# A change to a kernel

A Trainium2 kernel in raw Bass. Each change is traced through the code before it is run; then its result is given, and at the end why.

## The inputs

From the reference program:

~~~python
D_MODEL = 1024
BATCH = 1
SEQ = 128
DEPTH = 1
DEC_BATCH = 1
DEC_SEQ = 2048
PAST_LEN = 128
GRID_W = 64
D_HYENA = 512
D_RET = 512
N_RET_HEADS = 4
RET_HEAD_DIM = D_RET // N_RET_HEADS
RET_CHUNK = 128
SHORT_CONV = 3
FILTER_EMB = 33
FILTER_HIDDEN = 64
N_EXPERTS = 16
EC_CAPACITY_FACTOR = 2
D_EXPERT = 1024
ROPE_BASE = 10000.0
EPS = 1e-6
IN_COLS = 3 * D_HYENA + 4 * D_RET + 2 * D_MODEL
kernel_name = "hybrid_hyena_retention_ec_dit_step"
F32 = jnp.float32
~~~

The reference program's inputs, by name, type and shape:

~~~text
x_prompt: float32 [1, 128, 1024]
x_sample: float32 [1, 2048, 1024]
state_ret_fwd: float32 [1, 1, 4, 128, 128]
state_ret_bwd: float32 [1, 1, 4, 128, 128]
c: float32 [1, 1024]
c_ctx: float32 [1024]
w_mod: float32 [1, 1024, 6144]
b_mod: float32 [1, 6144]
norm1_g: float32 [1, 1024]
w_in: float32 [1, 1024, 5632]
hy_conv_w: float32 [1, 3, 1536]
hy_conv_b: float32 [1, 1536]
hy_f_w1: float32 [1, 33, 64]
hy_f_b1: float32 [1, 64]
hy_f_freq: float32 [1, 64]
hy_f_w2: float32 [1, 64, 64]
hy_f_b2: float32 [1, 64]
hy_f_w3: float32 [1, 64, 1024]
hy_decay: float32 [1, 1024]
hy_bias: float32 [1, 512]
ret_decay_fwd: float32 [1, 4]
ret_decay_bwd: float32 [1, 4]
ret_gn_g: float32 [1, 512]
w_hy_o: float32 [1, 512, 1024]
w_ret_o: float32 [1, 512, 1024]
w_out: float32 [1, 1024, 1024]
norm2_g: float32 [1, 1024]
w_router: float32 [1, 1024, 16]
w_e_gate: float32 [1, 16, 1024, 1024]
w_e_up: float32 [1, 16, 1024, 1024]
w_e_down: float32 [1, 16, 1024, 1024]
norm_f_g: float32 [1024]
~~~

## The kernel

This version passes the check below. Parts that the changes do not touch are left out, as marked.

~~~python
import numpy as np
import concourse.bass as bass
from concourse import mybir
from contextlib import ExitStack
F32 = mybir.dt.float32
I32 = mybir.dt.int32
BF16 = mybir.dt.bfloat16
F32R = mybir.dt.float32r
ALU = mybir.AluOpType
ACT = mybir.ActivationFunctionType
AX = mybir.AxisListType
P = 128
DM = 1024
KT = DM // P
LAT, CTX = 2048, 128
NLAT = LAT // P
NT = NLAT + 1
TOK = LAT + CTX
DH = 512
CB = DH // P
HEADS, HD = 4, 128
NE, CAP, CCAP = 16, 2 * LAT // 16, 2 * CTX // 16
FH = 64
N2, K1 = 32, 64
# ... lines 25 to 27 left out
class Steps:
    def __init__(self, sem, steps):
        self.sem = sem
        self.steps, self.k, self.next = list(steps), len(steps), 0
        assert len(set(self.steps)) == self.k
    def give(self, eng):
        eng.sem_inc(self.sem, 2 * self.k)
    def at(self, rnd, step):
        return (rnd + 2) * self.k + self.steps.index(step) + 1
    def inc(self, step):
        assert self.steps[self.next % self.k] == step, (self.steps[self.next % self.k], step)
        self.next += 1
        return self.sem, 1
# ... lines 41 to 54 left out
def makers(nc, ctx, s, phase):
    sb = lambda n, sh, dt=F32: ctx.enter_context(nc.sbuf_tensor(f"{phase}_{n}", sh, dt))
    pb = lambda n, sh: ctx.enter_context(nc.psum_tensor(f"{phase}_{n}", sh, F32))
    def sem(n):
        s["own"].append(s["stack"].enter_context(nc.semaphore(f"{phase}_{n}")))
        return s["own"][-1]
    return sb, pb, sem, lambda n, steps: Steps(sem(n), steps)
HAD = 16
def had(sp, *sems):
    for each in sems:
        for sem in each if isinstance(each, list) else [each]:
            sp.sem_inc(sem, HAD)
def retire(sp, s):
    for sem in s["last"]:
        sp.sem_clear(sem)
def take(v, k):
    return bass.ds(v, k)
def constants():
# ... lines 73 to 83 left out
    cf, ctf = position_features(np.arange(CTX, dtype=f8), CTX)
    cb, ctb = position_features(CTX - np.arange(CTX, dtype=f8), CTX)
    c["z"] = np.concatenate([np.concatenate([zf, cf], 1), np.concatenate([zb, cb], 1)], 0)
    negt = np.zeros((P, N2 + 2))
    negt[:64, :N2] = -tf.reshape(N2, K1).T
    negt[64:, :N2] = -tb.reshape(N2, K1).T
    negt[:, N2], negt[:, N2 + 1] = -ctf, -ctb
    c["negt"] = negt
    n1, k1 = np.arange(P)[:, None], np.arange(K1)[None, :]
    ph = -2 * np.pi * n1 * (k1 + 0.5) / P
    f1 = np.stack([np.cos(ph), np.sin(ph)], axis=2).reshape(P, P)
    f1[64:] *= -1.0
    c["f1"] = f1
    up = np.zeros((P, 2, P))
    up[:64, 0], up[64:, 1] = f1[:64], f1[:64]
    c["f1u"] = up.reshape(P, 2 * P)
    n2, k2 = np.arange(N2), np.arange(N2)
    tg = np.zeros((PAIRS, P, 448))
    for p in range(PAIRS):
        for b in range(2):
            kk = 2 * p + b
            ph = -2 * np.pi * (n2[:, None] * (kk + 0.5) / 4096 + n2[:, None] * k2[None, :] / N2)
            cs, sn = np.cos(ph), np.sin(ph)
            re = np.concatenate([cs, -sn], 0)
            im = np.concatenate([sn, cs], 0)
            rows = slice(64 * b, 64 * b + 64)
            for s, m in ((0, -im), (64, re), (128, re), (192, im), (256, im)):
                tg[p, rows, s + 32 * b:s + 32 * b + 32] = m
            ics, isn = cs.T, -sn.T
            tg[p, 32 * b:32 * b + 32, 320 + 64 * b:320 + 64 * b + 64] = np.concatenate([ics, isn], 1)
            tg[p, 64 + 32 * b:96 + 32 * b, 320 + 64 * b:320 + 64 * b + 64] = np.concatenate([-isn, ics], 1)
    c["tg"] = tg
    n1, k1 = np.arange(K1)[None, :], np.arange(K1)[:, None]
    ph = 2 * np.pi * n1 * (k1 + 0.5) / P
    c["f2"] = (np.stack([np.cos(ph), -np.sin(ph)], axis=1) * (2.0 / 4096)).reshape(P, K1)
    n, k = np.arange(256)[:, None], np.arange(P)[None, :]
    ph = -2 * np.pi * n * (k + 0.5) / 256
    cc = np.concatenate([np.cos(ph), np.sin(ph)], 1)
    cc[128:] *= -1.0
    c["cf"] = np.concatenate([cc[:128], cc[128:]], 1)
    ph = 2 * np.pi * np.arange(P)[None, :] * (np.arange(P)[:, None] + 0.5) / 256
    c["ci"] = np.concatenate([np.cos(ph), -np.sin(ph)], 1) * (2.0 / 256)
    inv = 10000.0 ** (-np.arange(32) / 32.0)
    pos = np.arange(LAT)
    ar, ac = (pos // GRID_W)[:, None] * inv, (pos % GRID_W)[:, None] * inv
    cos = np.concatenate([np.cos(ar), np.cos(ar), np.cos(ac), np.cos(ac)], 1)
    sin = np.concatenate([-np.sin(ar), np.sin(ar), -np.sin(ac), np.sin(ac)], 1)
    cos = np.concatenate([cos, np.ones((CTX, P))])
    sin = np.concatenate([sin, np.zeros((CTX, P))])
    c["rope"] = np.concatenate([cos, sin, cos * HD ** -0.5, sin * HD ** -0.5], 1).reshape(NT, P, 512)
    j, i = np.arange(P)[:, None], np.arange(P)[None, :]
    c["dist"] = np.concatenate([np.maximum(i - j, 0), np.maximum(j - i, 0),
                                np.broadcast_to(i + 1, (P, P)), np.broadcast_to(P - i, (P, P))], 1)
    c["expo"] = np.concatenate([P - 1 - j, j], 1)
# ... lines 138 to 143 stand in the diff
TWO_PI_A, TWO_PI_B = 6.28125, 1.93500518798828125e-3
# ... lines 145 to 158 stand in the diff
        w2 = sb("w2", [P, P])
        fcol = sb("fcol", [P, 3])
        fb = sb("fb", [P, 2])
        w3 = sb("w3", [P, DH])
        dec = sb("dec", [P, 3, DH])
        negt = sb("negt", [P, N2 + 2])
        bias0 = sb("bias0", [1, DH])
        f1 = sb("f1", [P, P])
        cf = sb("cf", [P, 512])
        arg = sb("arg", [P, TOK])
# ... lines 169 to 416 stand in the diff
                                       g1n[:].unsqueeze(2).broadcast_to([P, KT, 2]), ALU.add, ALU.mult)\
                 .then_inc(modr, 1)
def layout(x):
    c = np.ascontiguousarray
    o = {}
    o["xs"] = c(np.concatenate([x["x_sample"][0], x["x_prompt"][0]], 0).reshape(NT, P, DM))
    col = lambda v: c(v.reshape(-1, P).T)
    o["cond"] = c(np.stack([col(x["c"][0]), col(x["c_ctx"])], 2))
    o["w_mod"] = c(x["w_mod"][0].reshape(KT, P, 12, 512).transpose(2, 1, 0, 3))
    o["b_mod"] = c(x["b_mod"])
    o["norm1_g"] = col(x["norm1_g"][0])
    w = x["w_in"][0].reshape(KT, P, 5632)
    o["w_hy"] = c(w[:, :, :1536].reshape(KT, P, 3, CB, P).transpose(3, 1, 2, 0, 4))
    o["w_qkvg"] = c(w[:, :, 1536:3584].reshape(KT, P, 4, 512).transpose(2, 1, 0, 3))
    o["w_gates"] = c(w[:, :, 3584:].transpose(1, 0, 2))
    o["conv"] = c(np.concatenate([x["hy_conv_w"][0], x["hy_conv_b"]], 0).reshape(4, 3, CB, P).transpose(2, 3, 1, 0))
    o["f_w1"], o["f_w2"] = c(x["hy_f_w1"][0]), c(x["hy_f_w2"][0])
    o["f_col"] = c(np.tile(np.stack([x["hy_f_b1"][0], x["hy_f_freq"][0], x["hy_f_b2"][0]], 1), (2, 1)))
    o["f_w3"] = c(x["hy_f_w3"][0].reshape(FH, 2, DH).transpose(1, 0, 2).reshape(P, DH))
    o["decay"] = c(x["hy_decay"][0].reshape(2, DH))
    o["hy_bias"] = c(x["hy_bias"])
    o["ret_decay"] = c(np.concatenate([x["ret_decay_fwd"], x["ret_decay_bwd"]], 1))
    o["ret_gn_g"] = c(x["ret_gn_g"])
    o["state_f"] = c(x["state_ret_fwd"][0, 0].transpose(1, 0, 2).reshape(P, 512))
    o["state_b"] = c(x["state_ret_bwd"][0, 0].transpose(1, 0, 2).reshape(P, 512))
# ... lines 442 to 452 left out
    sb = lambda n, sh, dt=F32: ctx.enter_context(nc.sbuf_tensor(n, sh, dt))
# ... lines 454 to 460 left out
def log_decays_vector(v, lg, raw, tmp, done_a, done_v):
    a, y, w, r, e = (tmp[:, n, :] for n in range(5))
    v.scalar_tensor_tensor(a, raw[:], -1.0, raw[:], ALU.mult, ALU.max).then_inc(done_v, 1)
    v.wait_ge(done_a, 1)
    v.tensor_scalar(w, y, 1.0, None, ALU.add).then_inc(done_v, 1)
    v.wait_ge(done_a, 2)
    v.tensor_scalar(a, w, -1.0, 1e-30, ALU.add, ALU.max).then_inc(done_v, 1)
# ... lines 468 to 473 left out
    v.tensor_tensor(e, e, a, ALU.add).then_inc(done_v, 1)
# ... lines 475 to 477 left out
    v.scalar_tensor_tensor(lg[:], raw[:], 0.0, e, ALU.min, ALU.subtract).then_inc(done_v, 1)
def log_decays_scalar(act, tmp, done_a, done_v):
    a, y, w, r = (tmp[:, n, :] for n in range(4))
    act.wait_ge(done_v, 1)
    act.activation(y, a, ACT.Exp, scale=-1.0).then_inc(done_a, 1)
    act.wait_ge(done_v, 2)
    act.activation(r, w, ACT.Ln).then_inc(done_a, 1)
def phase_tokens(nc, d, s):
    with ExitStack() as ctx:
        sb, pb, sem, counted = makers(nc, ctx, s, "tokens")
# ... lines 488 to 509 left out
        raw = sb("raw", [P, 8])
# ... lines 511 to 514 left out
        dec = sb("dec", [P, 8])
# ... lines 516 to 522 left out
        PIECES = [(n, k) for n in range(4) for k in range(0, KT, 2)]
# ... lines 524 to 527 left out
        vst = [sem(f"st_v{h}") for h in range(2)]
        sst = [sem(f"st_state{h}") for h in range(2)]
        kst = [sem(f"st_kvb{h}") for h in range(2)]
# ... lines 531 to 535 left out
        PB = counted("pe_back", ["q", "k", "v", "g", "qkT", "kvf", "kvb"])
# ... lines 537 to 541 left out
        with nc.Block() as block:
            @block.sync
            def _(sp):
                had(sp, hst, qst, vst, kst, sst)
                sp.dma_start(raw[:], d["ret_decay"].partition_broadcast(P)).then_inc(ldc, 16)
                sp.dma_start(expo[:], d["expo"]).then_inc(ldc, 16)
                sp.dma_start(gn[:], d["ret_gn_g"].partition_broadcast(P)).then_inc(ldc, 16)
# ... lines 549 to 556 left out
                def stores(t, h, more):
# ... lines 558 to 563 left out
                    if not context:
                        sp.wait_ge(VB.sem, VB.at(t - 1, "s3"))
                        sp.dma_start(d["state"][take(t, 1)], state[:, h, :]).then_inc(sst[h], 16)
# ... lines 567 to 569 left out
                    sp.dma_start(d["v"][take(t, 1)], vs[:, h, :]).then_inc(vst[h], 16)
                    sp.wait_ge(GB.sem, GB.at(t, "gs"))
                    sp.dma_start(d["gs"][take(t, 1)], gs[:, h, :]).then_inc(vst[h], 16)
# ... lines 573 to 575 left out
                    if context:
                        sp.dma_start(d["new_b"].rearrange("e p c -> p e c"),
                                     kvb[:, h, :].rearrange("p (e c) -> p e c", e=HEADS)).then_inc(kst[h], 16)
# ... lines 579 to 581 left out
                    else:
                        sp.dma_start(d["kvb"][take(t, 1)], kvb[:, h, :]).then_inc(kst[h], 16)
# ... lines 584 to 598 left out
                for h in range(2):
                    rounds = (NT + 1 - h) // 2
                    sp.wait_ge(qst[h], 16 * rounds + HAD)
                    sp.wait_ge(vst[h], 32 * rounds + HAD)
                    sp.wait_ge(kst[h], 16 * rounds + HAD)
                    sp.wait_ge(sst[h], 16 * (NLAT // 2) + HAD)
                sp.wait_ge(hst, 16 * NT + HAD)
# ... lines 606 to 608 left out
            def _(pe):
# ... lines 610 to 631 left out
                def back_2(t, h):
# ... lines 633 to 642 left out
                    for n, name in enumerate(("kvf", "kvb")):
                        pe.wait_ge(GB.sem, GB.at(t, ("vzf", "vzb")[n]))
                        pe.wait_ge(AB.sem, AB.at(t, ("v", "silu")[n]))
# ... lines 646 to 661 left out
            def _(act):
# ... lines 663 to 669 left out
                act.activation(dec[:], lg[:], ACT.Exp, scale=float(P)).then_inc(cs, 1)
                act.wait_ge(cs, 4)
                def front(t, h, cond, k):
# ... lines 673 to 678 left out
                    act.activation(rstd[:, h:h + 1], ssq[:, h:h + 1], ACT.Sqrt, bias=eps[:]).then_inc(*AF.inc("sqrt"))
                    act.wait_ge(VF.sem, VF.at(t, "rstd"))
                    act.activation(xn[:], x[:, h, :], ACT.Copy, scale=rstd[:, h:h + 1]).then_inc(*AF.inc("xn"))
                    act.wait_ge(PF.sem, PF.at(t, "xT"))
                    act.wait_ge(hst, 16 * t + HAD)
                    act.wait_ge(VF.sem, VF.at(t - 1, "low"))
                    for m in range(KT // 2):
                        act.activation(hT[:, m, :], tp[:, P * m:P * m + P], ACT.Identity,
                                       bias=s["shift1"][:, m, cond:cond + 1], scale=s["scale1"][:, m, cond:cond + 1])\
# ... lines 688 to 691 left out
                    act.activation(hh[:, h].rearrange("p a b -> p (a b)"), hT[:].rearrange("p a b -> p (a b)"),
                                   ACT.Copy).then_inc(*AF.inc("high"))
                def back_1(t, h, k):
                    act.wait_ge(PB.sem, PB.at(t, "v"))
                    act.wait_ge(vst[h], 32 * k + HAD)
                    act.wait_ge(GB.sem, GB.at(t - 2, "vzb"))
                    act.activation(vs[:, h, :], pq[2][:], ACT.Copy).then_inc(*AB.inc("v"))
                    act.wait_ge(PB.sem, PB.at(t, "g"))
                    act.activation(gs[:, h, :], pq[3][:], ACT.Silu).then_inc(*AB.inc("silu"))
                    act.wait_ge(PB.sem, PB.at(t, "qkT"))
                    act.wait_ge(qst[h], 16 * k + HAD)
                    for n, name in enumerate(("qT", "kT")):
                        act.activation(qkT[:, h, n, :], qt[n][:], ACT.Copy).then_inc(*AB.inc(name))
                    act.wait_ge(PB.sem, PB.at(t, "kvb"))
                    act.wait_ge(kst[h], 16 * k + HAD)
                    act.activation(kvb[:, h, :], pq[3][:], ACT.Copy).then_inc(*AB.inc("kvb"))
# ... lines 708 to 722 left out
            def _(v):
# ... lines 724 to 729 left out
                def front(t, h, cond, k):
                    v.wait_ge(PF.sem, PF.at(t, "xT"))
                    v.wait_ge(hst, 16 * t + HAD)
                    v.wait_ge(AF.sem, AF.at(t - 1, "high"))
                    for m in range(KT // 2, KT):
                        v.tensor_scalar(hT[:, m, :], tp[:, P * m:P * m + P], s["scale1"][:, m, cond:cond + 1],
                                        s["shift1"][:, m, cond:cond + 1], ALU.mult, ALU.add).then_inc(*VF.inc(f"h{m}"))
# ... lines 737 to 745 left out
                def turn(t, h, k, n, name):
# ... lines 747 to 755 left out
                    part = lambda a: a.rearrange("p (e g u c) -> p e g u c", e=HEADS, g=2, u=2)
                    sin = rope[:, h, 2 * n + 1, :].rearrange("p (g u c) -> p g u c", g=2, u=2)
# ... lines 758 to 766 left out
                def back_2(t, h, k):
# ... lines 768 to 771 left out
                    for e in range(HEADS):
                        cut = slice(P * e, P * e + P)
# ... lines 774 to 811 left out
                    g.wait_ge(AB.sem, AB.at(t, "silu"))
# ... lines 813 to 821 left out
def phase_hyena_in(nc, d, s):
    GR = N2 // 4
    with ExitStack() as ctx:
        sb, pb, sem, counted = makers(nc, ctx, s, "hyin")
        hh = sb("hT_high", [P, KT, TOK], F32R)
        hl = sb("hT_low", [P, KT, TOK], F32R)
        raw = sb("w_hy", [P, KT, P])
# ... lines 829 to 834 left out
        f1 = sb("f1u", [P, 2 * P])
# ... lines 836 to 840 left out
        PIECES = [(b, HALF * g) for b in range(len(SPANS)) for g in range(2)]
# ... lines 842 to 850 left out
        wld = sem("ld_why")
# ... lines 852 to 860 left out
        PS = counted("pe_hy", sum(zs, []) + tail)
        AS = counted("act_hy", sum([zs[m] + [f"c{m}"] for m in range(3)], []) + [f"S{g}" for g in range(GR)])
        VS = counted("dve_hy", ["a0", "b0", "a1", "b1", "ul", "u"] + [f"T{g}" for g in range(GR)] + ["TC", "a2", "b2"])
        with nc.Block() as block:
# ... lines 865 to 870 left out
                    sp.wait_ge(VW.sem, VW.at(i, f"w{m - 1}") if m else VW.at(i - 1, "w2"))
# ... lines 872 to 943 left out
            def _(act):
# ... lines 945 to 953 left out
                def block_of(i):
                    for m in range(3):
# ... lines 956 to 970 left out
                        act.activation(c[:, m % 2, 1:ZW - 1], z[:, 1:ZW - 1], ACT.Identity,
                                       bias=conv[:, take(i, 1), m, 3], scale=conv[:, take(i, 1), m, 1])\
# ... lines 973 to 979 left out
                for m in range(len(PIECES)):
                    act.wait_ge(hld[m % 4], 16 * (m // 4 + 1))
                    src, at = piece(m)
# ... lines 983 to 988 left out
            def _(v):
# ... lines 990 to 1030 left out
                for m in range(len(PIECES)):
                    v.wait_ge(h_act, m + 1)
                    src, at = piece(m)
# ... lines 1034 to 1040 left out
def phase_spectrum(nc, d, s):
    SL = 4
    LOOP = PAIRS - SL
    with ExitStack() as ctx:
        sb, pb, sem, counted = makers(nc, ctx, s, "spectrum")
# ... lines 1046 to 1056 left out
        ld = [sem(f"ld_pair{n}") for n in range(SL)]
        st = [sem(f"st_pair{n}") for n in range(2)]
        PS = counted("pe_sp", ["kr", "ki", "u1", "u2"])
        PB = counted("pe_sp_back", ["q"])
        AS = counted("act_sp", ["kr", "ki"])
# ... lines 1062 to 1074 left out
        with nc.Block() as block:
            @block.sync
            def _(sp):
# ... lines 1078 to 1082 left out
                def store(t, m):
                    sp.wait_ge(AB.sem, AB.at(t, "q"))
                    sp.dma_start(pairs("qspec")[take(t, 1)], q[:, m % 2]).then_inc(st[m % 2], 16)
# ... lines 1086 to 1158 left out
def phase_hyena_out(nc, d, s):
    with ExitStack() as ctx:
        sb, pb, sem, counted = makers(nc, ctx, s, "hyout")
# ... lines 1162 to 1167 left out
        cf = sb("cfx", [P, 512])
# ... lines 1169 to 1172 left out
        py = pb("py", [P, 4, 512])
        pc = pb("pc", [P, 3, 512])
        ldc, stc = sem("ld_c4"), sem("st_c4")
        ld = [sem(f"ld_q{h}") for h in range(2)]
        st = [sem(f"st_y{h}") for h in range(2)]
        cpe, cdv = sem("ctx_pe"), sem("ctx_dve")
        PS = counted("pe_out", [f"y{g}" for g in range(4)])
        VS = counted("dve_out", [f"y{g}" for g in range(4)])
        with nc.Block() as block:
            @block.sync
            def _(sp):
# ... lines 1184 to 1191 left out
                def store(i, h):
                    sp.wait_ge(VS.sem, VS.at(i, "y3"))
                    sp.dma_start(d["yhy"][:, take(i, 1), 0:LAT], y[:, h, :]).then_inc(st[h], 16)
# ... lines 1195 to 1252 left out
def phase_retention(nc, d, s):
    SL = 4
    LOOP = 12
    with ExitStack() as ctx:
        sb, pb, sem, counted = makers(nc, ctx, s, "retention")
# ... lines 1258 to 1268 left out
        raw = sb("raw5", [P, 8])
        lg = sb("lg5", [P, 8])
        dec = sb("dec5", [P, 8])
# ... lines 1272 to 1277 left out
        on = sb("on", [P, 2, 512])
# ... lines 1279 to 1284 left out
        ld = [sem(f"ld_chunk{m}") for m in range(SL)]
# ... lines 1286 to 1298 left out
        def chunk(r):
            return NLAT if isinstance(r, int) and r == NLAT else r * -1 + (NLAT - 1)
# ... lines 1301 to 1306 left out
        with nc.Block() as block:
# ... lines 1308 to 1336 left out
            def _(pe):
# ... lines 1338 to 1341 left out
                def scores(r, m, k):
# ... lines 1343 to 1345 left out
                    for e in range(HEADS):
                        cut = slice(P * e, P * e + P)
                        mm = pe.matmul(pS[:, m % 2, cut], qkT[:, m, 1, cut], qkT[:, m, 0, cut], start=True, stop=True)
                    mm.then_inc(*PF.inc("s"))
                def outputs(r, m):
# ... lines 1351 to 1357 left out
                    for e in range(HEADS):
                        cut = slice(P * e, P * e + P)
# ... lines 1360 to 1365 left out
                def turn(r, h):
                    pe.wait_ge(VB.sem, VB.at(r, "y"))
                    pe.wait_ge(AY.sem, AY.at(r - 2, "yT"))
                    for e in range(HEADS):
                        cut = slice(P * e, P * e + P)
# ... lines 1371 to 1388 left out
            def _(act):
# ... lines 1390 to 1395 left out
                for n in range(2):
                    for e in range(HEADS):
                        act.activation(xi[:, n, e, :], dist[:, 2 + n, :], ACT.Exp,
                                       scale=lg[:, 4 * n + e:4 * n + e + 1]).then_inc(cs, 1)
# ... lines 1400 to 1496 left out
                    g.wait_ge(GB.sem, GB.at(r, "decay"))
# ... lines 1498 to 1507 left out
def phase_merge(nc, d, s):
    HC = KT // 2
    ROUNDS = 2 * len(SPANS)
    with ExitStack() as ctx:
        sb, pb, sem, counted = makers(nc, ctx, s, "merge")
        raw = sb("w_gates", [P, KT, 2, P])
# ... lines 1514 to 1522 left out
        part = sb("part", [P, 2, 512])
        m = sb("m6", [P, 2, 512])
        pg = pb("pg", [P, 2, 2, 512])
        py = pb("py6", [P, 2, 2, 512])
        gld = sem("ld_gates")
        wld = [sem(f"ld_wy{c}") for c in range(HC)]
# ... lines 1529 to 1533 left out
        PS = counted("pe_merge", [f"{n}{c}" for c in range(HC) for n in names])
        AH = counted("act_split", [f"h{q}" for q in range(KT)])
        VH = counted("dve_split", [f"h{q}" for q in range(KT)])
        AS = counted("act_merge", [f"{n}{c}" for c in range(HC) for n in names[:2]])
# ... lines 1538 to 1695 left out
ROW = DM + NE
def phase_out(nc, d, s):
    LOOP = NLAT - 2
    with ExitStack() as ctx:
        sb, pb, sem, counted = makers(nc, ctx, s, "out")
# ... lines 1701 to 1705 left out
        scale = sb("scale2", [P, 2, DM])
# ... lines 1707 to 1714 left out
        row = sb("row", [P, 2, ROW])
# ... lines 1716 to 1725 left out
        PIECES = [(512 * j, k) for j in range(2) for k in range(0, KT, 2)]
        wld = [sem(f"ld_wout{j}") for j in range(len(PIECES))]
        w_act, w_dve = sem("w_high_ready"), sem("w_split")
        mld = [sem(f"ld_m{h}") for h in range(2)]
        ld = [sem(f"ld_t{h}") for h in range(2)]
# ... lines 1731 to 1734 left out
        PB, PR = counted("pe_turn", ["hT"]), counted("pe_router", ["r"])
# ... lines 1736 to 1738 left out
        VR = counted("dve_router", ["mx", "rs", "aff", "row"])
# ... lines 1740 to 1760 left out
                    sp.wait_ge(VR.sem, VR.at(t, "row"))
# ... lines 1762 to 1935 left out
CTX_LO = CAP + 2 * CCAP
HID = CTX_LO + CCAP + CAP
# ... lines 1938 to 1940 left out
        sb, pb, sem, counted = makers(nc, ctx, s, "experts")
# ... lines 1942 to 1945 left out
        raw = sb("w_down_row", [P, DM])
# ... lines 1947 to 1952 left out
        met = sb("met", [P, 2], I32)
# ... lines 1954 to 1966 left out
        hid = sb("hid", [P, KT, HID], F32R)
# ... lines 1968 to 1976 left out
        pi = pb("pi9", [P, 512])
# ... lines 1978 to 2003 left out
        VM = counted("dve_below", [f"m{n}" for n in range(NLAT)] + ["mc"])
# ... lines 2005 to 2199 left out
                    v.tensor_tensor(met[:], pi[:, 0:2], caps[:], ALU.is_ge).then_inc(*RB.inc("met"))
                    v.wait_ge(RB.sem, RB.at(i, "met"))
# ... lines 2202 to 2230 left out
                v.tensor_tensor(tie[:], tie[:], over[:], ALU.add).then_inc(*R1.inc("sel"))
# ... lines 2232 to 2349 left out
        sb, pb, sem, counted = makers(nc, ctx, s, "final")
# ... lines 2351 to 2357 left out
        ld = [sem(f"ld_f{m}") for m in range(SL)]
        st = [sem(f"st_f{m}") for m in range(SL)]
        AS = counted("act_final", ["sq", "std"])
# ... lines 2361 to 2372 left out
                def store(t, m):
                    at = t * P if isinstance(t, int) else sp.snap(t * P)
                    sp.wait_ge(VS.sem, VS.at(t, "y"))
                    sp.dma_start(d["y_sample"][take(at, P), :], y[:, m]).then_inc(st[m], 16)
# ... lines 2377 to 2450 left out
~~~

## The check

Each version is built for the chip and then run in the instruction-level simulator with its race detector on. The run must end, and the outputs must be finite and agree with the reference within bounds. A version can fail by a data race, a semaphore race, a deadlock, NaN or inf, wrong values, a read of memory that it has not written, or a refusal by the build. The simulator fills memory that was never written with NaN and refuses most reads of bytes that still belong to an earlier tile. The race detector takes semaphore waits and drains, with what follows from them, as order. Queue order serves between TensorE's matmuls and transposes, except in the row-tile case below; on another engine it does not order a compute instruction's write after an earlier compute instruction's read, whatever the distance. It also counts as data races, when nothing orders them, two engines on one PSUM bank and 32-partition quadrant, reads included; two matmuls from different row tiles of one tiling mode into one bank and quadrant; and two Pool instructions in which different Q7 cores both read or both write the same 16 partitions, the cores being counted from each operand's start partition. A wait on an engine's compute instruction covers its earlier compute instructions. Most reads of SBUF or PSUM bytes last written under another tensor's name are refused, padding included.

## Change 1, to the kernel above

~~~diff
--- before.py
+++ after.py
@@ -138,6 +138,7 @@
     q = np.arange(P)
     c["seg"] = np.concatenate([(q[:, None] // 8 == q[None, :] // 8), (q[:, None] // 8 == q[None, :] // 8) &
                                (q[:, None] < q[None, :])], 1)
+    c["sel"] = (q[:, None] % 32 == np.arange(2)[None, :])
     c["caps"] = np.broadcast_to(np.array([CAP, CCAP]), (P, 2))
     c["slot"] = np.broadcast_to(np.arange(CAP), (P, CAP))
     return {k: np.ascontiguousarray(v, dtype=np.float32) for k, v in c.items()}
@@ -145,14 +146,17 @@
 TWO_PI_C = 2 * np.pi - TWO_PI_A - TWO_PI_B
 ROUND = 1.5 * 2.0 ** 23
 def phase_filters(nc, d, s):
-    CH = 12
+    CH, WB = 12, 3
+    CHUNKS = [(512 * b, min(512, TOK - 512 * b)) for b in range(5)]
     with ExitStack() as ctx:
         sb, pb, sem, counted = makers(nc, ctx, s, "filters")
-        wm = sb("wm", [P, 2, KT, 512])
+        wm = sb("wm", [P, WB, KT, 512])
         cond = sb("cond", [P, KT, 2])
-        scond = sb("scond", [P, KT, 2])
+        scond = sb("scond", [P, KT, 32])
+        sel = sb("sel", [P, 2])
         bmod = sb("bmod", [2, 6 * DM])
         g1n = sb("g1n", [P, KT])
+        parts = sb("parts", [P, 2, 512])
         mrow = sb("mrow", [2, 6 * DM])
         zt = sb("zt", [66, TOK])
         w1 = sb("w1", [66, P])
@@ -169,248 +173,274 @@
         rnd = sb("rnd", [P, TOK])
         hid1 = sb("hid1", [P, TOK])
         hid2 = sb("hid2", [P, N2 + 2, P])
-        hs = sb("hs", [P, 2, P])
-        env = sb("env", [P, 2, DH])
+        env = sb("env", [P, 3, DH])
         taps = sb("taps", [P, 2, DH])
-        spec = sb("spec", [P, 2, DH])
+        spec = sb("spec", [P, 2, 4, DH])
+        cspec = sb("cspec", [P, 2, DH])
         pa = pb("pa", [P, 5, 512])
         pm = pb("pm", [P, 2, 512])
-        pmt = pb("pmt", [P, P])
-        ld, lc = sem("ld_filter"), sem("ld_cond")
-        wld = [sem("wmod0"), sem("wmod1")]
-        silu, bar, modpe, modcol, modt, modr = (sem(x) for x in
-                                                ("silu_c", "clear", "mod_pe", "mod_col", "mod_t", "mod_r"))
-        sin_pe, sin_act, sin_dve = sem("sin_pe"), sem("sin_act"), sem("sin_dve")
-        wfree = sem("wmod_used")
-        ast = counted("act_taps", ["hid", "env"])
-        pst = counted("pe_taps", ["taps", "spec"])
-        vst = counted("dve_taps", ["taps", "spec"])
-        sst = [sem("spec_out0"), sem("spec_out1")]
+        pmt = pb("pmt", [P, 512])
+        lc, lz, ld = sem("ld_cond"), sem("ld_layer1"), sem("ld_filter")
+        wld = [sem(f"wmod{j}") for j in range(WB)]
+        silu, bar = sem("silu_c"), sem("clear")
+        modt, modr = sem("mod_t"), sem("mod_r")
+        PL = counted("pe_layer", ["z"])
+        AA, AL = counted("act_arg", ["arg"]), counted("act_sin", ["sin"])
+        VL = counted("dve_layer", ["r", "q", "a", "b", "c", "m"])
+        PM, VM = counted("pe_mod", ["parts"]), counted("dve_mod", ["parts"])
+        PR, VR = counted("pe_mod_row", ["row"]), counted("dve_mod_row", ["row"])
+        PT, PS = counted("pe_taps", ["taps"]), counted("pe_spec", ["spec"])
+        AE, AS = counted("act_env", ["env"]), counted("act_spec", ["spec"])
+        VT = counted("dve_taps", ["raw", "taps"])
+        kst = [sem(f"st_kspec{h}") for h in range(2)]
         outs = sem("mod_out")
-        cspec = sem("ctx_spec")
-        AHEAD = 4
-        def groups(eng, taps, chunk):
-            taps(0)
-            with eng.Fori(0, (CH - AHEAD) // 2, 1) as i:
-                for h in range(2):
-                    taps(i * 2 + (h + 1))
-                    chunk(i * 2 + (AHEAD + h), h)
-            with eng.Fori(CH - AHEAD + 1, N2 // 2, 1) as i:
-                taps(i)
+        cleared = sem("taps_cleared")
+        def mod_after(t):
+            return 4 + t // 3 if t % 3 == 2 and t // 3 < CH - 4 else None
         with nc.Block() as block:
             @block.sync
             def _(sp):
-                had(sp, modcol, sst)
+                had(sp, kst)
+                sp.dma_start(zt[:], d["z"]).then_inc(lz, 16)
+                sp.dma_start(fcol[:], d["f_col"]).then_inc(lz, 16)
+                sp.wait_ge(bar, 2)
+                for h, (r1, r2) in enumerate(((0, 0), (33, 64))):
+                    sp.dma_start(w1[r1:r1 + 33, 64 * h:64 * h + 64], d["f_w1"]).then_inc(lz, 16)
+                    sp.dma_start(w2[r2:r2 + 64, 64 * h:64 * h + 64], d["f_w2"]).then_inc(lz, 16)
                 sp.dma_start(cond[:], d["cond"]).then_inc(lc, 16)
+                sp.dma_start(sel[:], d["sel"]).then_inc(lc, 16)
+                for h in range(2):
+                    sp.dma_start(wm[:, h], d["w_mod"][h]).then_inc(wld[h], 16)
+                for dst, src in ((w3, "f_w3"), (negt, "negt"), (f1, "f1"), (cf, "cf"), (bias0, "hy_bias")):
+                    sp.dma_start(dst[:], d[src]).then_inc(ld, 16)
+                for h in range(2):
+                    sp.dma_start(dec[64 * h:64 * h + 64, 0, :], d["decay"][h:h + 1, :].partition_broadcast(64)).then_inc(ld, 16)
+                for n in range(2):
+                    sp.dma_start(dec[:, n + 1, :], d["decay"][n:n + 1, :].partition_broadcast(P)).then_inc(ld, 16)
                 sp.dma_start(bmod[:], d["b_mod"].partition_broadcast(2)).then_inc(lc, 16)
                 sp.dma_start(g1n[:], d["norm1_g"]).then_inc(lc, 16)
                 sp.dma_start(s["ident"][:], d["ident"]).then_inc(lc, 16)
-                for dst, src in ((zt, "z"), (w1, "f_w1"), (w2, "f_w2"), (fcol, "f_col"), (w3, "f_w3"),
-                                 (negt, "negt"), (f1, "f1"), (cf, "cf")):
-                    if src in ("f_w1", "f_w2"):
-                        continue
-                    sp.dma_start(dst[:], d[src]).then_inc(ld, 16)
-                sp.dma_start(bias0[:], d["hy_bias"]).then_inc(ld, 16)
-                sp.wait_ge(bar, 3)
-                for h, (r1, r2) in enumerate(((0, 0), (33, 64))):
-                    sp.dma_start(w1[r1:r1 + 33, 64 * h:64 * h + 64], d["f_w1"]).then_inc(ld, 16)
-                    sp.dma_start(w2[r2:r2 + 64, 64 * h:64 * h + 64], d["f_w2"]).then_inc(ld, 16)
-                for n, (lo, hi) in enumerate(((0, 64), (0, 128), (0, 128))):
-                    if n == 0:
-                        for h in range(2):
-                            sp.dma_start(dec[64 * h:64 * h + 64, 0, :],
-                                         d["decay"][h:h + 1, :].partition_broadcast(64)).then_inc(ld, 16)
-                    else:
-                        sp.dma_start(dec[:, n, :], d["decay"][n - 1:n, :].partition_broadcast(P)).then_inc(ld, 16)
+                def chunk(t):
+                    if t >= WB:
+                        sp.wait_ge(PM.sem, PM.at(t - WB, "parts"))
+                    sp.dma_start(wm[:, t % WB], d["w_mod"][t]).then_inc(wld[t % WB], 16)
+                for t in range(2, 4 + WB):
+                    chunk(t)
+                for t in range(N2):
+                    m = mod_after(t)
+                    if m is not None and m + WB < CH:
+                        chunk(m + WB)
+                    if t % 4 == 3:
+                        sp.wait_ge(AS.sem, AS.at(t, "spec"))
+                        sp.dma_start(d["kspec"][:, t - 3:t + 1, :], spec[:, t // 4 % 2]).then_inc(kst[t // 4 % 2], 16)
+                sp.wait_ge(VR.sem, VR.at(CH - 1, "row"))
+                sp.dma_start(d["mod"], mrow[:]).then_inc(outs, 16)
+                sp.wait_ge(AS.sem, AS.at(N2 + 1, "spec"))
+                sp.dma_start(d["cspec"].rearrange("a p c -> p a c"), cspec[:]).then_inc(outs, 16)
                 for h in range(2):
-                    sp.dma_start(wm[:, h], d["w_mod"][h:h + 1]).then_inc(wld[h], 16)
-                def chunk(t, h):
-                    sp.wait_ge(wfree, t + -1)
-                    sp.dma_start(wm[:, h], d["w_mod"][take(t, 1)]).then_inc(wld[h], 16)
-                def store(i):
-                    for h in range(2):
-                        t = i * 2 + h
-                        sp.wait_ge(vst.sem, vst.at(t, "spec"))
-                        sp.dma_start(d["kspec"][:, take(t, 1), :], spec[:, h, :]).then_inc(sst[h], 16)
-                for t in range(2, AHEAD + 2):
-                    chunk(t, t % 2)
-                store(0)
-                with sp.Fori(0, (CH - AHEAD) // 2 - 1, 1) as i:
-                    for h in range(2):
-                        store(i * 2 + (h + 1))
-                        chunk(i * 2 + (AHEAD + 2 + h), h)
-                with sp.Fori(CH - AHEAD - 1, N2 // 2, 1) as i:
-                    store(i)
-                sp.wait_ge(cspec, 2)
-                sp.dma_start(d["cspec"].rearrange("a p c -> p a c"), spec[:]).then_inc(outs, 16)
-                sp.wait_ge(modcol, CH + HAD)
-                sp.dma_start(d["mod"], mrow[:]).then_inc(outs, 16)
+                    sp.wait_ge(kst[h], 16 * 4 + HAD)
                 sp.wait_ge(outs, 32)
                 retire(sp, s)
             @block.tensor
             def _(pe):
-                pst.give(pe)
-                pe.wait_ge(ld, 16 * 15)
+                for steps in (PL, PM, PR, PT, PS):
+                    steps.give(pe)
+                def layer(n, w, src):
+                    b = n % 5
+                    at, m = CHUNKS[b]
+                    if n >= 5:
+                        pe.wait_ge(AL.sem, AL.at(n - 5, "sin"))
+                    pe.matmul(pa[:, b, 0:m], w[:], src[:, at:at + m], start=True, stop=True).then_inc(*PL.inc("z"))
+                def mod_parts(t):
+                    pe.wait_ge(wld[t % WB], 16 * (t // WB + 1))
+                    pe.wait_ge(VM.sem, VM.at(t - 2, "parts"))
+                    for k in range(KT):
+                        g = 32 * (k % 4)
+                        mm = pe.matmul(pm[g:g + 32, t % 2, :], scond[:, k, :], wm[:, t % WB, k, :],
+                                       start=(k < 4), stop=(k >= 4))
+                    mm.then_inc(*PM.inc("parts"))
+                def mod_row(t):
+                    pe.wait_ge(VM.sem, VM.at(t, "parts"))
+                    pe.wait_ge(VR.sem, VR.at(t - 1, "row"))
+                    pe.matmul(pmt[0:2, :], sel[:], parts[:, t % 2, :], start=True, stop=True).then_inc(*PR.inc("row"))
+                def taps_mm(t):
+                    pe.wait_ge(AL.sem, AL.at(5 + min(t // 8, 4), "sin"))
+                    if t in (0, N2 + 1):
+                        pe.wait_ge(cleared, 2)
+                    pe.wait_ge(VT.sem, VT.at(t - 2, "taps"))
+                    pe.matmul(pa[:, t % 2, :], hid2[:, t, :], w3[:], start=True, stop=True).then_inc(*PT.inc("taps"))
+                def spec_mm(t):
+                    pe.wait_ge(VT.sem, VT.at(t, "taps"))
+                    pe.wait_ge(AS.sem, AS.at(t - 2, "spec"))
+                    if t == 0:
+                        pe.wait_ge(AA.sem, AA.at(8, "arg"))
+                    pe.matmul(pa[:, 2 + t % 2, :], f1[:], taps[:, t % 2, :], start=True, stop=True)\
+                      .then_inc(*PS.inc("spec"))
+                pe.wait_ge(lz, 16 * 6)
                 for b in range(5):
-                    n = min(512, TOK - 512 * b)
-                    mm = pe.matmul(pa[:, b, 0:n], w1[:], zt[:, 512 * b:512 * b + n], start=True, stop=True)
-                mm.then_inc(sin_pe, 1)
-                def mod(t, h, after=True):
-                    pe.wait_ge(wld[h], (t // 2) * 16 + 16 if isinstance(t, int) else (t - h) * 8 + 16)
-                    if after:
-                        pe.wait_ge(modcol, t + (HAD - 1))
-                    for k in range(KT):
-                        mm = pe.matmul(pm[0:2, h, :], scond[:, k, :], wm[:, h, k, :],
-                                       start=(k == 0), stop=(k == KT - 1))
-                    mm.then_inc(wfree, 1)
+                    layer(b, w1, zt)
                 pe.wait_ge(silu, 1)
+                pe.wait_ge(lc, 16 * 5)
                 for t in range(2):
-                    mod(t, t % 2, False)
-                pe.wait_ge(sin_act, 2)
+                    mod_parts(t)
+                    if t:
+                        mod_row(t - 1)
+                mod_row(1)
                 for b in range(5):
-                    n = min(512, TOK - 512 * b)
-                    mm = pe.matmul(pa[:, b, 0:n], w2[:], hid1[:, 512 * b:512 * b + n], start=True, stop=True)
-                mm.then_inc(sin_pe, 1)
-                def taps_mm(t, h):
-                    pe.wait_ge(ast.sem, ast.at(t, "hid"))
-                    pe.wait_ge(vst.sem, vst.at(t - 2, "taps"))
-                    pe.matmul(pa[:, h, :], hs[:, h, :], w3[:], start=True, stop=True).then_inc(*pst.inc("taps"))
-                def spec_mm(t, h):
-                    pe.wait_ge(vst.sem, vst.at(t, "taps"))
-                    pe.wait_ge(vst.sem, vst.at(t - 2, "spec"))
-                    pe.matmul(pa[:, 2 + h, :], f1[:], taps[:, h, :], start=True, stop=True)\
-                      .then_inc(*pst.inc("spec"))
-                def pair(i):
+                    layer(5 + b, w2, hid1)
+                for t in range(2, 4):
+                    mod_parts(t)
+                    mod_row(t)
+                pe.wait_ge(ld, 16 * 9)
+                taps_mm(0)
+                for t in range(N2):
+                    taps_mm(t + 1)
+                    spec_mm(t)
+                    if t and mod_after(t - 1) is not None:
+                        mod_row(mod_after(t - 1))
+                    if mod_after(t) is not None:
+                        mod_parts(mod_after(t))
+                taps_mm(N2 + 1)
+                for r in range(2):
+                    pe.wait_ge(AS.sem, AS.at(N2 - 2 + r, "spec"))
+                    pe.wait_ge(VT.sem, VT.at(N2 + 1, "taps"))
                     for h in range(2):
-                        taps_mm(i * 2 + h, h)
-                        spec_mm(i * 2 + h, h)
-                for t in range(2, AHEAD):
-                    mod(t, t % 2)
-                groups(pe, pair, mod)
-                for h in range(2):
-                    pe.wait_ge(ast.sem, ast.at(N2 + h, "hid"))
-                    pe.wait_ge(vst.sem, vst.at(N2 + h - 2, "taps"))
-                    pe.matmul(pa[:, h, :], hs[:, h, :], w3[:], start=True, stop=True).then_inc(*pst.inc("taps"))
-                    pe.wait_ge(vst.sem, vst.at(N2 + h - 2, "spec"))
-                    pe.wait_ge(vst.sem, vst.at(N2 + h, "taps"))
-                    for r in range(2):
                         mm = pe.matmul(pa[:, 2 + r, :], cf[:, 256 * h + P * r:256 * h + P * r + P], taps[:, h, :],
                                        start=(h == 0), stop=(h == 1))
-                    mm.then_inc(*pst.inc("spec"))
-                pe.wait_ge(modcol, CH + HAD)
+                    mm.then_inc(*PS.inc("spec"))
+                pe.wait_ge(VR.sem, VR.at(CH - 1, "row"))
                 for m in range(2 * KT):
                     mm = pe.transpose(pmt[:, 2 * m:2 * m + 2], mrow[:, P * m:P * m + P], s["ident"][0:2, 0:2])
                 mm.then_inc(modt, 1)
             @block.scalar
             def _(act):
-                ast.give(act)
-                act.wait_ge(lc, 64)
-                act.activation(scond[:], cond[:], ACT.Silu).then_inc(silu, 1)
-                act.wait_ge(bar, 4)
-                for layer in range(2):
-                    act.wait_ge(sin_pe, layer + 1)
-                    act.activation(arg[:], pa[:].rearrange("p a b -> p (a b)")[:, 0:TOK], ACT.Identity,
-                                   bias=fb[:, layer:layer + 1], scale=fcol[:, 1:2]).then_inc(sin_act, 1)
-                    act.wait_ge(sin_dve, 5 * (layer + 1))
-                    if layer == 0:
-                        act.activation(hid1[:], arg[:], ACT.Sin).then_inc(sin_act, 1)
+                for steps in (AA, AL, AE, AS):
+                    steps.give(act)
+                act.wait_ge(lc, 32)
+                act.wait_ge(bar, 3)
+                act.activation(scond[:, :, 0:2], cond[:], ACT.Silu).then_inc(silu, 1)
+                act.wait_ge(bar, 5)
+                def argument(n):
+                    b, layer = n % 5, n // 5
+                    at, m = CHUNKS[b]
+                    act.wait_ge(PL.sem, PL.at(n, "z"))
+                    if n >= 5:
+                        act.wait_ge(AL.sem, AL.at(n - 5, "sin"))
+                    act.activation(arg[:, at:at + m], pa[:, b, 0:m], ACT.Identity,
+                                   bias=fb[:, layer:layer + 1], scale=fcol[:, 1:2]).then_inc(*AA.inc("arg"))
+                def sine(n):
+                    b = n % 5
+                    at, m = CHUNKS[b]
+                    act.wait_ge(VL.sem, VL.at(n, "m"))
+                    if n < 5:
+                        act.activation(hid1[:, at:at + m], arg[:, at:at + m], ACT.Sin).then_inc(*AL.inc("sin"))
+                        return
+                    for h in range(2):
+                        rows = slice(64 * h, 64 * h + 64)
+                        if b < 4:
+                            to = hid2[rows, 8 * b:8 * b + 8, 64 * h:64 * h + 64]
+                            mm = act.activation(to, arg[rows, at:at + m].rearrange("p (a b) -> p a b", b=K1), ACT.Sin)
+                        else:
+                            mm = act.activation(hid2[rows, N2 + h, :], arg[rows, at:at + m], ACT.Sin)
+                    mm.then_inc(*AL.inc("sin"))
+                def envelope(t):
+                    act.wait_ge(VT.sem, VT.at(t - 3, "taps"))
+                    act.activation(env[:, t % 3, :], dec[:, 0 if t < N2 else 1 + t - N2, :], ACT.Exp,
+                                   scale=negt[:, t:t + 1]).then_inc(*AE.inc("env"))
+                def spectrum(t):
+                    act.wait_ge(PS.sem, PS.at(t, "spec"))
+                    if t < N2:
+                        act.wait_ge(kst[t // 4 % 2], 16 * (t // 8) + HAD)
+                        act.activation(spec[:, t // 4 % 2, t % 4, :], pa[:, 2 + t % 2, :], ACT.Copy).then_inc(*AS.inc("spec"))
                     else:
-                        for h in range(2):
-                            a = arg[64 * h:64 * h + 64, 0:LAT].rearrange("p (a b) -> p a b", b=K1)
-                            act.activation(hid2[64 * h:64 * h + 64, 0:N2, 64 * h:64 * h + 64], a, ACT.Sin)\
-                               .then_inc(sin_act, 1)
-                            act.activation(hid2[64 * h:64 * h + 64, N2 + h, :],
-                                           arg[64 * h:64 * h + 64, LAT:TOK], ACT.Sin).then_inc(sin_act, 1)
-                act.wait_ge(bar, 9)
-                def group(t, h, direction):
-                    act.wait_ge(pst.sem, pst.at(t - 2, "taps"))
-                    act.activation(hs[:, h, :], hid2[:, take(t, 1), :], ACT.Copy).then_inc(*ast.inc("hid"))
-                    act.wait_ge(vst.sem, vst.at(t - 2, "taps"))
-                    act.activation(env[:, h, :], dec[:, direction, :], ACT.Exp, scale=negt[:, take(t, 1)])\
-                       .then_inc(*ast.inc("env"))
-                with act.Fori(0, N2 // 2, 1) as i:
-                    for h in range(2):
-                        group(i * 2 + h, h, 0)
-                for h in range(2):
-                    group(N2 + h, h, 1 + h)
+                        act.activation(cspec[:, t - N2, :], pa[:, 2 + t % 2, :], ACT.Copy).then_inc(*AS.inc("spec"))
+                argument(0)
+                for n in range(10):
+                    if n + 1 < 10 and n != 4:
+                        argument(n + 1)
+                    sine(n)
+                    if n == 4:
+                        argument(5)
+                act.wait_ge(ld, 16 * 9)
+                act.wait_ge(bar, 6)
+                envelope(0)
+                envelope(1)
+                for t in range(N2 + 2):
+                    if t + 2 < N2 + 2:
+                        envelope(t + 2)
+                    spectrum(t)
             @block.vector
             def _(v):
-                vst.give(v)
+                for steps in (VL, VM, VR, VT):
+                    steps.give(v)
                 v.memset(w1[:], 0.0).then_inc(bar, 1)
                 v.memset(w2[:], 0.0).then_inc(bar, 1)
+                v.memset(scond[:], 0.0).then_inc(bar, 1)
                 v.memset(hid2[:], 0.0).then_inc(bar, 1)
-                v.wait_ge(ld, 16 * 15)
+                v.wait_ge(lz, 16 * 6)
                 v.tensor_tensor(fb[:], fcol[:, 0:3:2], fcol[:, 1:2].broadcast_to([P, 2]), ALU.mult).then_inc(bar, 1)
-                def columns(t, h):
-                    v.wait_ge(wfree, t + 1)
-                    v.tensor_tensor(mrow[:, take(t * 512, 512)], pm[0:2, h, :], bmod[:, take(t * 512, 512)], ALU.add)\
-                     .then_inc(modcol, 1)
-                n = 0
-                for layer in range(2):
-                    v.wait_ge(sin_act, 2 * layer + 1)
-                    v.tensor_scalar(rnd[:], arg[:], float(1 / (2 * np.pi)), ROUND, ALU.mult, ALU.add)\
-                     .then_inc(sin_dve, 1)
-                    v.wait_ge(sin_dve, n + 1)
-                    v.tensor_scalar(rnd[:], rnd[:], -ROUND, None, ALU.add).then_inc(sin_dve, 1)
-                    for m, part in enumerate((TWO_PI_A, TWO_PI_B, TWO_PI_C)):
-                        v.wait_ge(sin_dve, n + 2 + m)
-                        if m < 2:
-                            v.scalar_tensor_tensor(arg[:], rnd[:], -part, arg[:], ALU.mult, ALU.add)\
-                             .then_inc(sin_dve, 1)
-                        else:
-                            v.scalar_tensor_tensor(rnd[:], rnd[:], -part, arg[:], ALU.mult, ALU.add)\
-                             .then_inc(bar, 1)
-                            v.wait_ge(bar, 5 + layer)
-                            v.tensor_scalar(arg[:], rnd[:], 3.1415925, -3.1415925, ALU.min, ALU.max)\
-                             .then_inc(sin_dve, 1)
-                    n += 5
-                    for t in range(2 * layer, 2 * layer + 2):
-                        columns(t, t % 2)
-                v.wait_ge(sin_act, 7)
-                v.memset(hid2[64:P, 0, 64:65], 0.0).then_inc(bar, 1)
-                v.memset(hid2[64:P, N2 + 1, 0:1], 0.0).then_inc(bar, 1)
+                def reduced(n):
+                    at, m = CHUNKS[n % 5]
+                    a, r = arg[:, at:at + m], rnd[:, at:at + m]
+                    v.wait_ge(AA.sem, AA.at(n, "arg"))
+                    v.tensor_scalar(r, a, float(1 / (2 * np.pi)), ROUND, ALU.mult, ALU.add).then_inc(*VL.inc("r"))
+                    v.wait_ge(VL.sem, VL.at(n, "r"))
+                    v.tensor_scalar(r, r, -ROUND, None, ALU.add).then_inc(*VL.inc("q"))
+                    v.wait_ge(VL.sem, VL.at(n, "q"))
+                    v.scalar_tensor_tensor(a, r, -TWO_PI_A, a, ALU.mult, ALU.add).then_inc(*VL.inc("a"))
+                    v.wait_ge(VL.sem, VL.at(n, "a"))
+                    v.scalar_tensor_tensor(a, r, -TWO_PI_B, a, ALU.mult, ALU.add).then_inc(*VL.inc("b"))
+                    v.wait_ge(VL.sem, VL.at(n, "b"))
+                    v.scalar_tensor_tensor(r, r, -TWO_PI_C, a, ALU.mult, ALU.add).then_inc(*VL.inc("c"))
+                    v.wait_ge(VL.sem, VL.at(n, "c"))
+                    v.tensor_scalar(a, r, 3.1415925, -3.1415925, ALU.min, ALU.max).then_inc(*VL.inc("m"))
+                def mod_parts(t):
+                    v.wait_ge(PM.sem, PM.at(t, "parts"))
+                    v.wait_ge(PR.sem, PR.at(t - 2, "row"))
+                    v.tensor_copy(parts[:, t % 2, :], pm[:, t % 2, :]).then_inc(*VM.inc("parts"))
+                def mod_row(t):
+                    v.wait_ge(PR.sem, PR.at(t, "row"))
+                    cut = slice(512 * t, 512 * t + 512)
+                    v.tensor_tensor(mrow[:, cut], pmt[0:2, :], bmod[:, cut], ALU.add).then_inc(*VR.inc("row"))
+                def taps_of(t):
+                    v.wait_ge(PT.sem, PT.at(t, "taps"))
+                    v.wait_ge(AE.sem, AE.at(t, "env"))
+                    v.wait_ge(PS.sem, PS.at(t - 2, "spec"))
+                    if t not in (0, N2):
+                        v.engine_nop().then_inc(*VT.inc("raw"))
+                        v.tensor_tensor(taps[:, t % 2, :], pa[:, t % 2, :], env[:, t % 3, :], ALU.mult)\
+                         .then_inc(*VT.inc("taps"))
+                        return
+                    v.tensor_tensor(taps[:, t % 2, :], pa[:, t % 2, :], env[:, t % 3, :], ALU.mult).then_inc(*VT.inc("raw"))
+                    v.wait_ge(VT.sem, VT.at(t, "raw"))
+                    v.tensor_tensor(taps[0:1, t % 2, :], taps[0:1, t % 2, :], bias0[:], ALU.add).then_inc(*VT.inc("taps"))
+                for n in range(5):
+                    reduced(n)
+                v.wait_ge(ld, 16 * 9)
                 v.scalar_tensor_tensor(dec[:], dec[:], -1.0, dec[:], ALU.mult, ALU.max).then_inc(bar, 1)
-                def taps_of(t, h):
-                    v.wait_ge(pst.sem, pst.at(t, "taps"))
-                    v.wait_ge(ast.sem, ast.at(t, "env"))
-                    v.wait_ge(pst.sem, pst.at(t - 2, "spec"))
-                    v.tensor_tensor(taps[:, h, :], pa[:, h, :], env[:, h, :], ALU.mult)\
-                     .then_inc(*vst.inc("taps"))
-                def tap_zero(t, h):
-                    v.wait_ge(pst.sem, pst.at(t, "taps"))
-                    v.wait_ge(ast.sem, ast.at(t, "env"))
-                    v.wait_ge(pst.sem, pst.at(t - 2, "spec"))
-                    v.tensor_tensor(taps[:, h, :], pa[:, h, :], env[:, h, :], ALU.mult).then_inc(bar, 1)
-                def spec_of(t, h, k):
-                    v.wait_ge(pst.sem, pst.at(t, "spec"))
-                    v.wait_ge(sst[h], k * 16 + HAD)
-                    v.tensor_copy(spec[:, h, :], pa[:, 2 + h, :]).then_inc(*vst.inc("spec"))
-                def skip_weight(count):
-                    v.wait_ge(bar, count)
-                    v.tensor_tensor(taps[0:1, 0, :], taps[0:1, 0, :], bias0[:], ALU.add)\
-                     .then_inc(*vst.inc("taps"))
-                def pair(i):
-                    if isinstance(i, int) and i == 0:
-                        tap_zero(0, 0)
-                        skip_weight(10)
-                        spec_of(0, 0, 0)
-                        taps_of(1, 1)
-                        spec_of(1, 1, 0)
-                        return
-                    for h in range(2):
-                        taps_of(i * 2 + h, h)
-                        spec_of(i * 2 + h, h, i)
-                groups(v, pair, columns)
-                tap_zero(N2, 0)
-                skip_weight(11)
-                v.wait_ge(sst[0], N2 * 8 + HAD)
-                v.wait_ge(sst[1], N2 * 8 + HAD)
-                v.wait_ge(pst.sem, pst.at(N2, "spec"))
-                v.engine_nop().then_inc(*vst.inc("spec"))
-                taps_of(N2 + 1, 1)
-                v.wait_ge(pst.sem, pst.at(N2 + 1, "spec"))
-                for r in range(2):
-                    v.tensor_copy(spec[:, r, :], pa[:, 2 + r, :]).then_inc(cspec, 1)
+                reduced(5)
+                reduced(6)
+                v.wait_ge(lc, 16 * 5)
+                mod_parts(0)
+                mod_parts(1)
+                mod_row(0)
+                mod_row(1)
+                for n in range(7, 10):
+                    reduced(n)
+                for t in range(2, 4):
+                    mod_parts(t)
+                    mod_row(t)
+                v.wait_ge(AL.sem, AL.at(9, "sin"))
+                v.memset(hid2[64:P, 0, 64:65], 0.0).then_inc(cleared, 1)
+                v.memset(hid2[64:P, N2 + 1, 0:1], 0.0).then_inc(cleared, 1)
+                taps_of(0)
+                for t in range(N2):
+                    taps_of(t + 1)
+                    if t and mod_after(t - 1) is not None:
+                        mod_row(mod_after(t - 1))
+                    if mod_after(t) is not None:
+                        mod_parts(mod_after(t))
+                taps_of(N2 + 1)
                 v.wait_ge(modt, 1)
                 v.tensor_copy(s["shift1"][:], pmt[:, 0:2 * KT].rearrange("p (a b) -> p a b", b=2)).then_inc(modr, 1)
                 v.scalar_tensor_tensor(s["scale1"][:], pmt[:, 2 * KT:4 * KT].rearrange("p (a b) -> p a b", b=2), 1.0,
~~~

### Trace

1. The hunks in order.
 - `constants`: adds `c["sel"]`, [128,2], one where q%32 == column.
 - Setup: `WB = 3`, five `CHUNKS`; `wm` three slots, `scond` [P,KT,32], `sel`, `parts`, `env` three slots, `spec` [P,2,4,DH], `cspec`; `hs` goes; `pmt` becomes a full bank. PSUM: `pa` 5 banks, `pm` 2, `pmt` 1.
 - Semaphores: `Steps` counters PL, AA, AL, VL, PM, VM, PR, VR, PT, PS, AE, AS, VT; plain `lc`, `lz`, `ld`, `wld`, `silu`, `bar`, `modt`, `modr`, `kst`, `outs`, `cleared`.
 - sync: loads reordered, stores in groups of four.
 - PE, ACT, DVE: Fori loops become unrolled loops; the modulation product is split over four column groups and summed through `sel`.

2. Space. Bytes per partition: `wm` 3·8·512·4 = 49152; `bmod` and `mrow` 24576 each; `zt`, `arg`, `rnd`, `hid1` 8704 each = 34816; `hid2` 34·128·4 = 17408; `w3` 2048; `dec` 6144; `env` 6144; `taps` 4096; `spec` 16384; `cspec` 4096; `parts` 4096; `cf` 2048; `bias0` 2048; `scond` 1024; small ones near 2.2 KB. The sum is about 191.8 KB, near 187.5 KiB. The persistent tensors in `s` and the exact limit are not printed; `ident`, `shift1` and `scale1` suggest little. About 20 KiB stays below 208 KiB, so this closes unless `s` is large. PSUM is exactly 8 banks.

3. Load counts. `lz`: `zt`, `fcol`, two `w1`, two `w2` = 6, and waits ask 16·6. `lc`: `cond`, `sel`, `bmod`, `g1n`, `ident` = 5. ACT waits `lc` 32 before reading `cond`. Can other increments meet that wait? The first two DMAs on `lc` are `cond` and `sel`, but the three later ones are issued on the same queue without any wait between. The Trainium skill (DMA page) says completion is not FIFO per issuing engine and that a count can be filled by a later DMA's partial completions. So `act.wait_ge(lc, 32)` can be met by `bmod` and `sel` while `cond` is still in flight. Does anything order them? `sp.wait_ge(bar, 2)` stands before all five. After `sel` come `wm` loads, nine `ld` loads, then `bmod`, with no SP wait between. The later `chunk(2)` (t < WB) also does not wait. So a wait at 32 out of 80, with five increments outstanding, is a genuinely partial wait.

4. Is that order supplied elsewhere? ACT after `lc` 32 waits `bar` 3, which comes from memsets on DVE, independent of `lc`; then it reads `cond[:]` in the Silu. No other wait covers `cond`. By contrast the removed code waited `lc` at 64, the whole of its four increments (`cond`, `bmod`, `g1n`, `ident`). The removed code also used `wld[h]` per slot. The new intermediate wait is thus a new form. The other partial waits: `wld[t % WB]` at 16·(t//WB+1); slot t+3 is issued only after `PM.at(t, "parts")`, and PE has waited the slot's earlier load before that, so one load is outstanding. `ld` has 5+2+2 = 9 and is always waited at 144. `lz` is waited only at 96. `kst` waits need each earlier store alone.

5. `kst`: group g (t//4) goes to half g%2. ACT `spectrum(t)` waits 16·(t//8)+HAD. For t = 8, 16+16: group 0 stored. For t = 16, 32+16: group 2's store was issued after `AS.at(11)`, and ACT had passed the wait for group 0 before that. One outstanding. The last wait 16·4+16 = 80 equals four stores per half. Closed.

6. `bar` counts. DVE: w1, w2, scond, hid2, fb, dec = 6. SP waits 2 before writing `w1`, `w2`; ACT waits 3 before `scond`, 5 before `fb`, 6 before `dec`. All from one in-order engine. Closed. PE waits `lz` 96, and the weight DMAs are themselves behind `bar` 2, so zero blocks are covered.

7. Layers, PE against ACT. n=0..4 write bank b; layer 2 n waits `AL.at(n-5,"sin")`, after ACT argument n-5 read `pa` bank and sine wrote `hid1`. `argument(5)` waits `AL.at(0)`; it rewrites `arg` chunk 0 after sine(0). ACT order: argument(0), argument(1), sine(0), ... at n=3 argument(4), sine(3), n=4 sine(4), argument(5). Then n=5: argument(6), sine(5). PE's layer(5) needs `sin` 0, reached, but PE first does mod 0, 1 and `mod_row(1)`, needing `VR`. DVE does reduced(0..4), waits `ld`, then reduced(5), which needs `AA.at(5)`, which needs PL 5, which needs PE past `mod_row(1)`. PE `mod_row(0)` waits `VM.at(0,"parts")`.

8. That is followed on. DVE order: `reduced(5)`, `reduced(6)`, and only then `mod_parts(0)`. PE order: `layer(0..4)`, `mod_parts(0)`, `mod_parts(1)`, `mod_row(0)` waiting `VM.at(0, "parts")`, and only later `layer(5)`. DVE's `reduced(5)` waits `AA.at(5, "arg")`; ACT's `argument(5)` waits `PL.at(5, "z")`, incremented by `layer(5)`. `at(5)` is (5+2)·1+5-5+1 = 8; `give` adds 2, the five layers bring it to 7, so 8 needs the sixth. VM at(0) = 3 while `give` left 2, so PE's wait is not satisfied early. The cycle is PE `mod_row(0)` → DVE `mod_parts(0)` → DVE `reduced(5)` → ACT `argument(5)` → PE `layer(5)` → PE `mod_row(0)`.

9. Is the cycle real on every schedule? Each queue runs in program order, per the skill's overview of engines with their own instruction stream. No condition skips `mod_row` in `if t: mod_row(t - 1)` at t=1: it is `mod_row(0)`. Reduced(0..4) complete; `ld` 144 arrives, since SP's loads come before `chunk(3)`, whose `PM.at(0)` is reached. Nothing else increments `VM` or `PL`. The three engines stop for good.

10. Remaining places, briefly. `pm[g:g+32, t % 2, :]`: M = 32 in column groups 0, 32, 64, 96 with K = 128, one row tile; each quadrant has its own `start` at k<4, so zero regions are separate. `parts` is full 128 partitions, and `scond` zeros make unused rows zero; `sel` sums rows q%32 = 0 and 1. Values agree.

11. PS step in the context part: each r waits its bank (`AS` 30, 31), increments 32 and 33; `taps` slots 0 and 1 hold rounds 32 and 33. `spectrum(32)` reads bank 2 while r=1 writes bank 3. `mod_after` gives chunks 4..11 at t = 2, 5, ..., 23. Fine.

12. Weighing. The partial `lc` wait of step 3 is a possible semaphore race: the wait at 32 can be met by other DMAs' increments. A detector could report it once ACT reaches that wait, which lies before the stop of step 8. Against it, all five `lc` increments come from one SP queue, and whether the checker treats DMAs of one queue as ordered is not stated; by the skill they are not. The deadlock is certain on every schedule, and the kernel's data arrival does not matter to it. The forecast is that the run stops with PE at `mod_row(0)`, DVE at `reduced(5)` and ACT at `argument(5)`, with the semaphore race on `lc` as the second candidate.

Verdict before the run: it deadlocks (chance of passing: 2 in 100).

### Result

The version failed with a semaphore race.

~~~text
SemaphoreRace: SP (I-74) increments semaphore 100:filters_ld_cond from 32 to 48 and is not ordered after Activation (I-534)'s wait for it >= 32, which can be met by SP (I-61) (incremented it to 16), SP (I-62) (incremented it to 32) and also by SP (I-62) (incremented it to 32) and this update: on hardware the wait may pass after either.
~~~

## Trying a fix

Step 3 found it: I-61 and I-62 are `cond` and `sel`, I-74 is `bmod` (32 to 48), and I-534 is `act.wait_ge(lc, 32)`. The three later loads need their own semaphore, leaving `lc` a total of 32. Step 8's deadlock is also cured, by delaying both early `mod_row` calls.

~~~diff
--- before.py
+++ after.py
@@ -182,4 +182,5 @@
         pmt = pb("pmt", [P, 512])
         lc, lz, ld = sem("ld_cond"), sem("ld_layer1"), sem("ld_filter")
+        lm = sem("ld_mod")
         wld = [sem(f"wmod{j}") for j in range(WB)]
         silu, bar = sem("silu_c"), sem("clear")
@@ -218,7 +219,7 @@
                 for n in range(2):
                     sp.dma_start(dec[:, n + 1, :], d["decay"][n:n + 1, :].partition_broadcast(P)).then_inc(ld, 16)
-                sp.dma_start(bmod[:], d["b_mod"].partition_broadcast(2)).then_inc(lc, 16)
-                sp.dma_start(g1n[:], d["norm1_g"]).then_inc(lc, 16)
-                sp.dma_start(s["ident"][:], d["ident"]).then_inc(lc, 16)
+                sp.dma_start(bmod[:], d["b_mod"].partition_broadcast(2)).then_inc(lm, 16)
+                sp.dma_start(g1n[:], d["norm1_g"]).then_inc(lm, 16)
+                sp.dma_start(s["ident"][:], d["ident"]).then_inc(lm, 16)
                 def chunk(t):
                     if t >= WB:
@@ -281,12 +282,11 @@
                     layer(b, w1, zt)
                 pe.wait_ge(silu, 1)
-                pe.wait_ge(lc, 16 * 5)
+                pe.wait_ge(lm, 16 * 3)
                 for t in range(2):
                     mod_parts(t)
-                    if t:
-                        mod_row(t - 1)
-                mod_row(1)
                 for b in range(5):
                     layer(5 + b, w2, hid1)
+                for t in range(2):
+                    mod_row(t)
                 for t in range(2, 4):
                     mod_parts(t)
@@ -421,5 +421,5 @@
                 reduced(5)
                 reduced(6)
-                v.wait_ge(lc, 16 * 5)
+                v.wait_ge(lm, 16 * 3)
                 mod_parts(0)
                 mod_parts(1)
~~~

`lc` now ends at 32 and `lm` at 48, each waited for in full; PE gets `sel` through `silu`. `layer(5)` to `layer(9)` need only `sin` 0 to 4, so `reduced(5)` and `reduced(6)` finish before `mod_parts(0)` on DVE releases `mod_row(0)`. The printed order closes without a cycle. One more semaphore, the tight SBUF total and faults hidden behind the first report remain as risks, judged smaller than the two cures. Chance of passing: 82 in 100.

The patched version passed the check.

The run confirms that the two cures together pass the check; it was not run on a chip. Neither cure was run alone, and no run reported the deadlock. The `lm` lines cure the race and leave ACT's early Silu free of `bmod`; the moved `mod_row` calls remove the cycle of steps 7 to 9, which gives up issuing them ahead of `layer(5)`. "need their own semaphore" is too strong: a separate semaphore for `cond`, or a wait for 80, would also serve.

## Why change 1 failed

The deciding rule is in the Trainium skill's DMA page: completion is not FIFO per issuing engine, and a later DMA's increments can fill a shared count. The replaced code waited 64, the whole of its four `lc` loads.

By that skill page a chip would be exposed too: Silu could read `cond` before it has landed (not run).

The second fault follows from in-order queues: a wait never ends when the instruction that would meet it depends on one queued behind that wait.

The trace in hindsight. Step 3 reached the real cause, but step 12 ranked it below the deadlock as only "a possible semaphore race". It said that whether DMAs of one queue are ordered "is not stated". The check does state that semaphore waits and drains give order, with queue order serving between TensorE instructions. SP has no wait between `cond` and `bmod`, so the report needs no unlucky timing. The wait is ACT's first after `give`, and SP's only wait before `bmod`, `sp.wait_ge(bar, 2)`, needs just two memsets, so both are reached before the stop at `mod_row(0)`.

Steps 7 to 9 hold: the printed order deadlocks, though the verdict built on them was not what the run reported.

Step 2's total is also wrong. Its listed large items give 198656 bytes, and with about 1.8 KB of small ones roughly 195.8 KiB, not 187.5. About 12 KiB is left below 208, not 20, before the persistent tensors in `s`. The build was not refused.

To carry over. When several unordered DMAs share one semaphore, a wait below their full total does not prove that any particular load has landed; give an early consumer's loads a semaphore whose full total it waits for, or order the later loads behind that wait or behind the increments that it counts. When a certain deadlock is also found, ask which fault the run meets first.
